# A change to a kernel

A Trainium2 kernel in Tile. Each change is traced through the code before it is run; then its result is given, and at the end why.

## The inputs

From the reference program:

~~~python
D_MODEL = 2048
BATCH = 1
SEQ = 256
DEPTH = 2
HEAD_DIM = 64
N_HEADS_A = D_MODEL // HEAD_DIM
N_KV_A = N_HEADS_A // 8
GROUP_A = N_HEADS_A // N_KV_A
N_HEADS_B = D_MODEL // HEAD_DIM
WINDOW = 128
BLOCK = 128
D_FF = 4 * D_MODEL
N_MIXERS = 2
N_A_LAYERS = (DEPTH + 1) // 2
N_B_LAYERS = DEPTH // 2
RMS_EPS = 1e-5
kernel_name = "hybrid_swa_sink_alibi_stickbreaking_sqrelu"
_drawn_inputs = setup_inputs
def setup_inputs(seed: int = 0) -> dict:
    key = jax.random.key(seed)
    ks = jax.random.split(key, 12)
    d = D_MODEL
    qkv_a = (N_HEADS_A + 2 * N_KV_A) * HEAD_DIM
    qkv_b = 3 * N_HEADS_B * HEAD_DIM
    x = jax.random.normal(ks[0], (BATCH, SEQ, d), jnp.float32)
    a_w_qkv = jax.random.normal(ks[1], (N_A_LAYERS, d, qkv_a), jnp.float32) * d ** -0.5
    a_w_o = jax.random.normal(ks[2], (N_A_LAYERS, N_HEADS_A * HEAD_DIM, d), jnp.float32) * (N_HEADS_A * HEAD_DIM) ** -0.5
    a_sinks = jax.random.normal(ks[3], (N_A_LAYERS, N_HEADS_A), jnp.float32) * 0.5
    b_w_qkv = jax.random.normal(ks[4], (N_B_LAYERS, d, qkv_b), jnp.float32) * d ** -0.5
    b_w_o = jax.random.normal(ks[5], (N_B_LAYERS, N_HEADS_B * HEAD_DIM, d), jnp.float32) * (N_HEADS_B * HEAD_DIM) ** -0.5
    norm_mix = 1.0 + 0.02 * jax.random.normal(ks[6], (DEPTH, d), jnp.float32)
    norm_mlp = 1.0 + 0.02 * jax.random.normal(ks[7], (DEPTH, d), jnp.float32)
    mlp_w_in = jax.random.normal(ks[8], (DEPTH, d, D_FF), jnp.float32) * d ** -0.5
    mlp_w_out = jax.random.normal(ks[9], (DEPTH, D_FF, d), jnp.float32) * D_FF ** -0.5
    final_norm = 1.0 + 0.02 * jax.random.normal(ks[10], (d,), jnp.float32)
    return {"x": x, "a_w_qkv": a_w_qkv, "a_w_o": a_w_o, "a_sinks": a_sinks,
            "b_w_qkv": b_w_qkv, "b_w_o": b_w_o, "norm_mix": norm_mix,
            "norm_mlp": norm_mlp, "mlp_w_in": mlp_w_in, "mlp_w_out": mlp_w_out,
            "final_norm": final_norm}
def setup_inputs(seed=0):
    import zlib
    import numpy as np
    out = dict(_drawn_inputs(seed))
    spreads = {}
    factors = {'norm_mix': 3.948, 'final_norm': 8.187, 'a_sinks': 5.729, 'norm_mlp': 3.301}
    for name, (base, spread) in spreads.items():
        noise = np.random.default_rng([zlib.crc32(name.encode()), seed]).standard_normal(out[name].shape)
        drawn = base * np.exp(spread * noise) if base else spread * noise
        out[name] = __import__('jax').numpy.asarray(drawn.astype(out[name].dtype))
    for name, factor in factors.items():
        out[name] = (out[name] * factor).astype(out[name].dtype)
    return out
~~~

## The kernel

This version passes the check below.

~~~python
import math
from collections import deque
from contextlib import ExitStack
import concourse.bass as bass
import concourse.tile as tile
from concourse import mybir
from concourse.masks import make_identity
from concourse._compat import with_exitstack
F32 = mybir.dt.float32
F32R = mybir.dt.float32r
AF = mybir.ActivationFunctionType
ALU = mybir.AluOpType
AX = mybir.AxisListType
ET = mybir.EngineType
P = 128
S = 256
D = 2048
HD = 64
NH = 32
NKV = 4
DFF = 8192
NDT = D // P
KC = 8
WC = 256
HALF = DFF // 2
EPS = 1e-5
BIG = 1e30
UK = 4
AHEAD = 4
PIECES = 1
RAWS = 3
class WeightStream:
    def __init__(self, nc, pool, specs):
        self.nc, self.pool, self.specs = nc, pool, specs
        self.raws, self.tiles, self.used, self.pieces, self.rest = [], [], 0, 0, None
        self.lead, self.place = 3, 0
    def transfers(self):
        if len(self.raws) < len(self.specs):
            raw = self.pool.tile([P, KC, WC], F32, name="wraw", bufs=RAWS)
            self.raws.append(raw)
            for place, src in self.specs[len(self.raws) - 1]:
                yield self.nc.sync.dma_start(out=place(raw), in_=src)
    def load(self):
        for _ in self.transfers():
            pass
    def split(self):
        nc = self.nc
        unit, piece = divmod(self.pieces, PIECES)
        if unit >= min(self.used + self.lead, len(self.specs) * KC // UK):
            return
        if piece == 0:
            self.tiles.append(self.pool.tile([P, 2, UK, WC], F32R, name="wsplit", bufs=AHEAD + 1))
        n = UK // PIECES
        c, t0 = divmod(unit * UK + piece * n, KC)
        raw, wt = self.raws[c][:, t0 : t0 + n], self.tiles[unit][:, :, piece * n : (piece + 1) * n]
        self.low()
        nc.scalar.copy(out=wt[:, 0], in_=raw)
        self.rest = raw, wt, t0 + n == KC
        self.pieces += 1
    def low(self):
        if self.rest:
            raw, wt, last = self.rest
            self.nc.vector.tensor_tensor(out=wt[:, 1], in0=raw, in1=wt[:, 0].bitcast(F32), op=ALU.subtract)
            self.rest = None
            if last:
                self.load()
    def tick(self):
        if self.place % 2 == 0:
            self.split()
        else:
            self.low()
        self.place += 1
    def next(self):
        self.used += 1
        self.place = 0
        while self.pieces < self.used * PIECES:
            self.split()
        if self.pieces == self.used * PIECES:
            self.low()
        return self.tiles[self.used - 1]
def plain(w, k0, c0):
    src = w[k0 * P : (k0 + KC) * P, c0 : c0 + WC].rearrange("(t p) c -> p t c", p=P)
    return [(lambda raw: raw, src)]
def in_parts(w, k0, c0):
    loads = []
    for t in range(0, KC, UK):
        src = w[(k0 + t) * P : (k0 + t + UK) * P, c0 : c0 + WC].rearrange("(t p) c -> p t c", p=P)
        loads.append((lambda raw, t=t: raw[:, t : t + UK], src))
    return loads
def query_pairs(w, k0, c0, c1):
    loads = []
    for u in range(2):
        for part, c in enumerate((c0, c1)):
            src = w[k0 * P : (k0 + KC) * P, c + u * HD : c + (u + 1) * HD].rearrange("(t p) c -> p t c", p=P)
            o = (2 * u + part) * HD
            loads.append((lambda raw, o=o: raw[:, :, o : o + HD], src))
    return loads
def paired_rows(w, gp, c0):
    loads = []
    for par in range(2):
        r0 = gp * 1024 + par * 512
        src = w[r0 : r0 + 512, c0 : c0 + WC].rearrange("(t d) c -> d t c", d=HD)
        loads.append((lambda raw, par=par: raw[par * HD : (par + 1) * HD], src))
    return loads
@with_exitstack
def trunk_kernel(ctx: ExitStack, tc, x, a_w_qkv, a_w_o, a_sinks, b_w_qkv, b_w_o, norm_mix, norm_mlp,
                 mlp_w_in, mlp_w_out, final_norm, out):
    nc = tc.nc
    x, out = x[0], out[0]
    wqa, woa, wqb, wob = a_w_qkv[0], a_w_o[0], b_w_qkv[0], b_w_o[0]
    halves = (0, KC)
    def columns(w):
        cs = range(0, D, WC)
        return [(k, c) for k in halves for c in cs[:2]] + [(k, c) for c in cs[2:] for k in halves]
    specs = [in_parts(wqa, 0, D), plain(wqa, KC, D)] + [plain(wqa, k, D + WC) for k in halves]
    for gp in range(2):
        for i in range(0, 8, 2):
            c0 = gp * 1024 + i * HD
            specs += [query_pairs(wqa, k, c0, c0 + 512) for k in halves]
    specs += [paired_rows(woa, k // KC, c0) for k, c0 in columns(woa)]
    def mlp_specs(l):
        r = []
        for hf in range(2):
            for c0 in range(hf * HALF, (hf + 1) * HALF, WC):
                r += [plain(mlp_w_in[l], k, c0) for k in halves]
            for c0 in range(0, D, WC):
                r += [plain(mlp_w_out[l], hf * 32 + k, c0) for k in range(0, 32, KC)]
        return r
    specs += mlp_specs(0)
    for c0 in range(0, D, WC):
        for base in (2 * D, D, 0):
            specs += [plain(wqb, k, base + c0) for k in halves]
    specs += [plain(wob, k, c0) for k, c0 in columns(wob)]
    specs += mlp_specs(1)
    const = ctx.enter_context(tc.tile_pool(name="const", bufs=1))
    stat = ctx.enter_context(tc.tile_pool(name="stat", bufs=1))
    wpool = ctx.enter_context(tc.tile_pool(name="wpool", bufs=3))
    psum = ctx.enter_context(tc.tile_pool(name="psum", bufs=1, space=bass.MemoryType.PSUM))
    ctx.enter_context(tc.manual_schedule(engines={ET.PE, ET.Activation, ET.DVE}))
    W = WeightStream(nc, wpool, specs)
    side = deque()
    def between():
        if side:
            for stage in side.popleft():
                stage()
        W.tick()
    def plan(*stages):
        for place, stage in stages:
            while len(side) <= place:
                side.append([])
            side[place].append(stage)
    def drain():
        while side:
            for stage in side.popleft():
                stage()
    def bank(tag, bufs):
        return psum.tile([P, 512], F32, name=tag, bufs=bufs)
    ident = const.tile([P, P], F32, name="ident")
    make_identity(nc, ident)
    ones = const.tile([P, P], F32, name="ones")
    nc.vector.memset(ones, 1.0)
    xT = const.tile([P, NDT, S], F32, name="xT")
    xg = const.tile([P, NDT, 2, S], F32R, name="xg")
    gains = const.tile([P, 5, NDT], F32, name="gains")
    def prep(gain, dts):
        g = [gains[:, gain, dt : dt + 1] for dt in dts]
        for n, dt in enumerate(dts):
            nc.scalar.activation(out=xg[:, dt, 0, :], in_=xT[:, dt, :], func=AF.Copy, scale=g[n])
        for n, dt in enumerate(dts):
            nc.vector.scalar_tensor_tensor(out=xg[:, dt, 1, :], in0=xT[:, dt, :], scalar=g[n],
                                           in1=xg[:, dt, 0, :].bitcast(F32), op0=ALU.mult, op1=ALU.subtract)
    def squares(dts, acc):
        sqs = [stat.tile([P, S], F32, name="sq", tag="ta", bufs=3) if dt else acc for dt in dts]
        def square():
            for sq, dt in zip(sqs, dts):
                nc.scalar.activation(out=sq, in_=xT[:, dt, :], func=AF.Square)
        def add():
            for sq, dt in zip(sqs, dts):
                if dt:
                    nc.vector.tensor_add(out=acc, in0=acc, in1=sq)
        plan((1, square), (2, add))
    def rsqrt(sums, n, name):
        v = stat.tile([P, n], F32, name=f"v{n}", tag="tb", bufs=3)
        nc.vector.tensor_scalar(out=v, in0=sums, scalar1=1.0 / D, scalar2=EPS, op0=ALU.mult, op1=ALU.add)
        s = stat.tile([P, n], F32, name=f"s{n}", tag="tb", bufs=3)
        nc.scalar.sqrt(s, v)
        nc.vector.reciprocal(out=s, in_=s)
        a = stat.tile([P, n], F32, name=f"a{n}", tag="tb", bufs=3)
        nc.vector.scalar_tensor_tensor(out=a, in0=s, scalar=-0.5, in1=s, op0=ALU.mult, op1=ALU.mult)
        nc.vector.tensor_mul(out=a, in0=a, in1=v)
        r = stat.tile([P, n], F32, name=name, bufs=2)
        nc.vector.scalar_tensor_tensor(out=r, in0=a, scalar=1.5, in1=s, op0=ALU.add, op1=ALU.mult)
        return r
    def row_scale(acc):
        b = bank("s", 4)
        nc.tensor.matmul(b[:, :S], lhsT=ones, rhs=acc, start=True, stop=True)
        return rsqrt(b[:, :S], S, "rbc")
    def col_scale(parts):
        b = bank("s", 4)
        for n, part in enumerate(parts):
            for tt in range(2):
                nc.tensor.matmul(b[:, 2 * tt : 2 * tt + 2], lhsT=part[:, tt * P : (tt + 1) * P], rhs=ones[:, :2],
                                 start=(n == tt == 0), stop=(n == len(parts) - 1 and tt == 1))
        return rsqrt(b[:, :4], 4, "rcol")
    def two_banks():
        return [bank("m", 4) for _ in range(2)]
    def chunk(banks, c, nk, act, one=False):
        for t in range(KC):
            kt = c * KC + t
            last = kt == nk - 1
            if t % UK == 0:
                wt = W.next()
            if one:
                for j in range(2):
                    wh, wl = [wt[:, u, t % UK, j * P : (j + 1) * P] for u in range(2)]
                    for n, (w, u) in enumerate(((wh, 0), (wh, 1), (wl, 0))):
                        nc.tensor.matmul(banks[j][:, :S], lhsT=w, rhs=act[:, kt, u, :], start=(kt == 0 and n == 0),
                                         stop=(last and n == 2))
            else:
                for u, cols in ((1, S), (0, 2 * S)):
                    for j in range(2):
                        nc.tensor.matmul(banks[j][:, :cols], lhsT=wt[:, u, t % UK, j * P : (j + 1) * P],
                                         rhs=act[:, kt, : cols // S, :], start=(kt == 0 and u == 1),
                                         stop=(last and u == 0), skip_group_check=True)
            between()
    def proj(nk, act, one=False):
        banks = two_banks()
        for c in range(nk // KC):
            chunk(banks, c, nk, act, one)
        return banks
    def proj_v(act):
        banks = two_banks()
        for kt in range(NDT):
            last = kt == NDT - 1
            if kt % UK == 0:
                wt = W.next()
            for u, cols in ((1, S), (0, 2 * S)):
                for tt in range(2):
                    nc.tensor.matmul(banks[tt][:, :cols], lhsT=act[:, kt, u, tt * P : (tt + 1) * P],
                                     rhs=wt[:, : cols // S, kt % UK, :], start=(kt == 0 and u == 1),
                                     stop=(last and u == 0), skip_group_check=True)
            between()
        return banks
    def summed(tmp, b, name="t"):
        low = stat.tile([P, S], F32, name="low", tag="ta", bufs=3)
        nc.scalar.copy(out=low, in_=b[:, S:])
        t = stat.tile([P, S], F32, name=name, tag="tb", bufs=3)
        nc.vector.tensor_add(out=t, in0=b[:, :S], in1=low)
        return t
    def split(hi, lo, src, wait=None):
        nc.scalar.copy(out=hi, in_=src)
        def low():
            nc.vector.tensor_tensor(out=lo, in0=src, in1=hi.bitcast(F32), op=ALU.subtract)
        if wait is None:
            low()
        else:
            plan((wait, low))
    def scaled(tmp, banks, r, name, one=False):
        ts = [b[:, :S] if one else summed(tmp, b) for b in banks]
        fs = [tmp.tile([P, S], F32, name=f"{name}f", bufs=2) for _ in ts]
        for f, t in zip(fs, ts):
            nc.vector.tensor_mul(out=f, in0=t, in1=r)
        hls = [tmp.tile([P, 2, S], F32R, name=f"{name}hl", bufs=2) for _ in ts]
        def parts():
            for f, hl in zip(fs, hls):
                split(hl[:, 0, :], hl[:, 1, :], f, 0)
        plan((0, parts))
        return list(zip(fs, hls))
    def residual(b, dt, one=False):
        if one:
            nc.vector.tensor_add(out=xT[:, dt, :], in0=b[:, :S], in1=xT[:, dt, :])
            return
        t = stat.tile([P, S], F32, name="res", tag="ta", bufs=3)
        nc.vector.tensor_add(out=t, in0=b[:, :S], in1=xT[:, dt, :])
        nc.vector.tensor_add(out=xT[:, dt, :], in0=b[:, S:], in1=t)
    def ended(banks, j, gain, acc):
        dts = (2 * j, 2 * j + 1)
        for b, dt in zip(banks, dts):
            residual(b, dt)
        prep(gain, dts)
        squares(dts, acc)
    def new_acc():
        return stat.tile([P, S], F32, name="acc", bufs=2)
    def pair_scores(qf, q, kf, k):
        heads = [(slice(hh * HD, (hh + 1) * HD), bank("s", 4)) for hh in range(2)]
        for n, (u, v) in enumerate(((0, 0), (1, 0), (0, 1))):
            for rows, b in heads:
                nc.tensor.matmul(b[:, :S], lhsT=q[rows, u, P:], rhs=k[rows, v, :], start=(n == 0), stop=(n == 2))
        for rows, b in heads:
            nc.tensor.matmul(b[:, S : S + P], lhsT=qf[rows, :P], rhs=kf[rows, :P], start=True, stop=True)
        return [b for _, b in heads]
    def transposed(p, hi, lo):
        b = bank("s", 4)
        for n, src in enumerate((p[:, S : S + P], p[:, 0:P], p[:, P:S])):
            nc.tensor.transpose(b[:, n * P : (n + 1) * P], src, ident)
        split(hi, lo, b[:, : 3 * P].rearrange("p (n q) -> p n q", n=3), 0)
    def out_proj(attnT, gain):
        acc = new_acc()
        first = [two_banks(), two_banks()]
        for c in range(2):
            for j in range(2):
                chunk(first[j], c, NDT, attnT)
                if c:
                    ended(first[j], j, gain, acc)
        for j in range(2, 8):
            ended(proj(NDT, attnT), j, gain, acc)
        return acc
    def rescale(acc, col=False):
        def row():
            scale["row"] = row_scale(acc)
        def column():
            scale["col"] = col_scale([acc])
        plan((9, row))
        if col:
            plan((10, column))
    def values_in(banks, vpad):
        rc = scale["col"]
        for tt, b in enumerate(banks):
            low = stat.tile([P, S], F32, name="low", tag="ta", bufs=3)
            nc.scalar.activation(out=low, in_=b[:, S:], func=AF.Copy, scale=rc[:, 2 * tt : 2 * tt + 1])
            vf = stat.tile([P, 2, 2, HD], F32, name="vf", tag="tb", bufs=3)
            nc.vector.scalar_tensor_tensor(out=vf.rearrange("p g u d -> p (g u d)"), in0=b[:, :S],
                                           scalar=rc[:, 2 * tt : 2 * tt + 1], in1=low, op0=ALU.mult, op1=ALU.add)
            plan((0, lambda tt=tt, vf=vf: split(vpad[:, 0, tt, :, 0::2, :], vpad[:, 1, tt, :, 0::2, :], vf, 0)))
    def query_scale():
        r8 = stat.tile([P, S], F32, name="r8")
        nc.vector.tensor_scalar_mul(out=r8, in0=scale["row"], scalar1=1.0 / math.sqrt(HD))
        return r8
    scale = {}
    with tc.tile_pool(name="attn_a", bufs=1) as tmp, ExitStack() as second:
        k = tmp.tile([P, 2, 2, S], F32R, name="ka")
        kf = tmp.tile([P, 2, S], F32, name="kfa")
        vpad = tmp.tile([P, 2, 2, 2, 3, HD], F32R, name="vpad")
        nc.gpsimd.memset(vpad.bitcast(F32), 0.0)
        sums = tmp.tile([P, 4], F32, name="sums")
        nc.gpsimd.memset(sums, 1.0)
        with tc.tile_pool(name="start", bufs=1) as start:
            xin = [start.tile([P, D], F32, name=f"xin{tt}") for tt in range(2)]
            norms = [norm_mix.rearrange("l (t p) -> (l t) p", p=P), norm_mlp.rearrange("l (t p) -> (l t) p", p=P),
                     final_norm.rearrange("(t p) -> t p", p=P)]
            grows = [start.tile([2 * NDT, P], F32, name="grow0"), start.tile([3 * NDT, P], F32, name="grow1")]
            first = W.transfers()
            for c0, c1 in ((0, 512), (512, 1024), (1024, D)):
                for tt in range(2):
                    nc.sync.dma_start(out=xin[tt][:, c0:c1], in_=x[tt * P : (tt + 1) * P, c0:c1])
                if c0 == 0:
                    nc.sync.dma_start(out=grows[0], in_=norms[0])
                next(first, None)
            nc.sync.dma_start(out=grows[1][: 2 * NDT], in_=norms[1])
            nc.sync.dma_start(out=grows[1][2 * NDT :], in_=norms[2])
            for _ in range(RAWS - 1):
                W.load()
            sinks = tmp.tile([P, NH], F32, name="sinks")
            nc.scalar.dma_start(out=sinks, in_=a_sinks.to_broadcast([P, NH]))
            nsinks = tmp.tile([P, NH], F32, name="nsinks")
            nc.gpsimd.tensor_scalar(out=nsinks, in0=sinks, scalar1=-1.0, scalar2=None, op0=ALU.mult)
            dist = tmp.tile([P, 3 * P], F32, name="dist")
            nc.gpsimd.iota(dist[:, :S], pattern=[[-1, S]], base=P, channel_multiplier=1,
                           allow_small_or_imprecise_dtypes=True)
            nc.gpsimd.affine_select(out=dist[:, :S], in_=dist[:, :S], pattern=[[-1, S]], compare_op=ALU.is_ge,
                                    fill=BIG, base=P, channel_multiplier=1)
            nc.gpsimd.affine_select(out=dist[:, :S], in_=dist[:, :S], pattern=[[1, S]], compare_op=ALU.is_gt,
                                    fill=BIG, base=0, channel_multiplier=-1)
            nc.gpsimd.tensor_copy(out=dist[:, S:], in_=dist[:, P:S])
            warm = start.tile([P, 1], F32, name="warm")
            nc.scalar.activation(out=warm, in_=ones[:, :1], func=AF.Copy)
            def gains_in(n):
                b = bank("s", 4)
                rows = grows[n].shape[0]
                nc.tensor.transpose(b[:, :rows], grows[n], ident[:rows, :rows])
                nc.vector.tensor_copy(out=gains[:, 2 * n : 2 * n + rows // NDT, :].rearrange("p l t -> p (l t)"),
                                      in_=b[:, :rows])
            def turn(dt):
                b = bank("s", 4)
                for tt in range(2):
                    nc.tensor.transpose(b[:, tt * P : (tt + 1) * P], xin[tt][:, dt * P : (dt + 1) * P], ident)
                g = gains[:, 0, dt : dt + 1]
                nc.scalar.activation(out=xg[:, dt, 0, :], in_=b[:, :S], func=AF.Copy, scale=g)
                if dt % 4 != 2:
                    nc.scalar.copy(out=xT[:, dt, :], in_=b[:, :S])
                def low():
                    nc.vector.scalar_tensor_tensor(out=xg[:, dt, 1, :], in0=b[:, :S], scalar=g,
                                                   in1=xg[:, dt, 0, :].bitcast(F32), op0=ALU.mult, op1=ALU.subtract)
                    if dt % 4 == 2:
                        nc.vector.tensor_copy(out=xT[:, dt, :], in_=b[:, :S])
                if dt < 4:
                    low()
                else:
                    plan((0, low))
            def token_squares(tt):
                junk = start.tile([P, D], F32, name="junk")
                nc.scalar.activation(out=junk, in_=xin[tt], func=AF.Square, accum_out=sums[:, 2 * tt : 2 * tt + 1])
            def token_scale():
                scale["col"] = rsqrt(sums, 4, "rcol")
            def spread():
                b = bank("s", 4)
                for tt in range(2):
                    diag = stat.tile([P, P], F32, name="diag", tag="tb", bufs=3)
                    nc.vector.tensor_scalar_mul(out=diag, in0=ident, scalar1=scale["col"][:, 2 * tt : 2 * tt + 1])
                    nc.tensor.matmul(b[:, tt * P : (tt + 1) * P], lhsT=ones, rhs=diag, start=(tt == 0), stop=(tt == 1))
                scale["row"] = stat.tile([P, S], F32, name="rbc", bufs=2)
                nc.scalar.copy(out=scale["row"], in_=b[:, :S])
            def keys_in():
                for gp, b in enumerate(keys):
                    t = summed(tmp, b)
                    nc.vector.tensor_mul(out=kf[:, gp, :], in0=t, in1=scale["row"])
                    plan((0, lambda gp=gp: split(k[:, gp, 0, :], k[:, gp, 1, :], kf[:, gp, :], 0)))
            gains_in(0)
            for dt in range(4):
                turn(dt)
            plan(*[(dt - 4, lambda dt=dt: turn(dt)) for dt in range(4, NDT)], (12, lambda: token_squares(0)))
            keys = proj(NDT, xg)
            W.lead = 3
            plan((5, lambda: token_squares(1)), (4, lambda: gains_in(1)), (6, token_scale), (12, spread), (12, keys_in))
            values_in(proj_v(xg), vpad)
            r8 = query_scale()
        attnT = second.enter_context(tc.tile_pool(name="attn_a_out", bufs=1)).tile([P, NDT, 2, S], F32R, name="attnT")
        def head_pair(gp, i, qf, q):
            heads = (gp * 16 + i, gp * 16 + 8 + i)
            st = {}
            blocks = (slice(0, S), slice(S, S + P))
            def scores():
                sc = st["sc"] = tmp.tile([P, 2, 3 * P], F32, name="sc", bufs=4)
                for hh, b in enumerate(pair_scores(qf, q, kf[:, gp, :], k[:, gp])):
                    nc.vector.scalar_tensor_tensor(out=sc[:, hh, :], in0=dist,
                                                   scalar=-(2.0 ** (-8.0 * (heads[hh] + 1) / NH)),
                                                   in1=b[:, : 3 * P], op0=ALU.mult, op1=ALU.add)
                mx = tmp.tile([P, 2, 3], F32, name="mx", bufs=2)
                nc.vector.tensor_reduce(out=mx, in_=sc.rearrange("p h (b k) -> p h b k", k=P), axis=AX.X, op=ALU.max)
                nc.vector.tensor_max(out=mx[:, :, 1], in0=mx[:, :, 0], in1=mx[:, :, 1])
                nm = st["nm"] = tmp.tile([P, 2, 2], F32, name="nm", bufs=4)
                es = st["es"] = tmp.tile([P, 2, 2], F32, name="es", bufs=4)
                snk = nsinks[:, heads[0] : heads[1] + 1 : 8].unsqueeze(2).to_broadcast([P, 2, 2])
                nc.vector.scalar_tensor_tensor(out=nm, in0=mx[:, :, 1:3], scalar=-1.0, in1=snk,
                                               op0=ALU.mult, op1=ALU.min)
                nc.vector.tensor_sub(out=es, in0=nm, in1=snk)
            def powers():
                sc, nm, es = st["sc"], st["nm"], st["es"]
                den = st["den"] = tmp.tile([P, 2, 2], F32, name="den", bufs=4)
                for hh in range(2):
                    for blk, cols in enumerate(blocks):
                        nc.scalar.activation(out=sc[:, hh, cols], in_=sc[:, hh, cols], func=AF.Exp,
                                             bias=nm[:, hh, blk : blk + 1], scale=1.0,
                                             accum_out=den[:, hh, blk : blk + 1])
                nc.scalar.activation(out=es, in_=es, func=AF.Exp)
            def total():
                den = st["den"]
                nc.vector.tensor_add(out=den, in0=den, in1=st["es"])
                nc.vector.reciprocal(out=den, in_=den)
            def normalise():
                sc, den = st["sc"], st["den"]
                for hh in range(2):
                    for blk, cols in enumerate(blocks):
                        nc.scalar.activation(out=sc[:, hh, cols], in_=sc[:, hh, cols], func=AF.Copy,
                                             scale=den[:, hh, blk : blk + 1])
            def turned(pTs, u, hh):
                transposed(st["sc"][:, hh, :], pTs[hh][:, 0, :, u, :], pTs[hh][:, 1, :, u, :])
            return (scores, powers, total, normalise), turned
        def values(pTs, gp, i):
            o = bank("s", 4)
            ops = []
            for hh in range(2):
                vs = [[vpad[:, part, kt, gp, hh : hh + 2, :] for kt in range(2)] for part in range(2)]
                ps = [pTs[hh][:, part].rearrange("p n u q -> p (n u q)") for part in range(2)]
                for v, p in ((0, 0), (0, 1), (1, 0)):
                    ops += [(o, vs[v][0], ps[p][:, : 2 * S]), (o[:, S:], vs[v][1], ps[p][:, 2 * S :])]
            ops[-2:] = ops[:-3:-1]
            for n, (out, v, p) in enumerate(ops):
                nc.tensor.matmul(out, lhsT=v, rhs=p, start=(n == 0), stop=(n == len(ops) - 1))
            hi, lo = [attnT[:, gp * 8 + i : gp * 8 + i + 2, part, :].rearrange("p u (n q) -> p u n q", n=2) for part in range(2)]
            split(hi, lo, o.rearrange("p (n u q) -> p u n q", n=2, u=2), 0)
        older = None
        for n in range(8):
            gp, i = n // 4, n % 4 * 2
            qs = scaled(tmp, proj(NDT, xg, True), r8, "q", True)
            pair = [head_pair(gp, i + u, *qs[u]) for u in range(2)]
            pTs = [tmp.tile([P, 2, 3, 2, P], F32R, name="pTa", bufs=2) for _ in range(2)]
            late = [lambda u=u, hh=hh, t=pair[u][1], pTs=pTs: t(pTs, u, hh) for u in range(2) for hh in range(2)]
            late.append(lambda pTs=pTs, gp=gp, i=i: values(pTs, gp, i))
            if older:
                plan(*zip((1, 1, 7, 8, 14) if n < 7 else (0, 3, 3, 6, 12), older))
            if n < 7:
                plan(*zip((2, 6, 7, 13), pair[0][0]), *zip((5, 9, 13, 14), pair[1][0]))
            else:
                plan(*zip((2, 3, 4, 6), pair[0][0]), *zip((3, 6, 8, 11), pair[1][0]), *zip((10, 12, 13, 13, 18), late))
            older = late
        W.lead = 2
        acc = out_proj(attnT, 2)
    def mlp(layer, next_gain, acc):
        W.lead = AHEAD
        rescale(acc)
        with tc.tile_pool(name=f"mlp{layer}", bufs=1) as tmp:
            h = tmp.tile([P, 32, 2, S], F32R, name="h")
            for hf in range(2):
                for j in range(16):
                    banks = proj(NDT, xg)
                    for u in range(2):
                        t = summed(tmp, banks[u])
                        nc.vector.scalar_tensor_tensor(out=t, in0=t, scalar=0.0, in1=scale["row"], op0=ALU.max, op1=ALU.mult)
                        sq = stat.tile([P, S], F32, name="hsq", tag="tb", bufs=3)
                        nc.scalar.activation(out=sq, in_=t, func=AF.Square)
                        split(h[:, 2 * j + u, 0, :], h[:, 2 * j + u, 1, :], sq)
                if hf == 1:
                    acc = new_acc()
                for j in range(8):
                    if next_gain == 4 and hf == 1 and j == 7:
                        return acc, h
                    banks = proj(32, h)
                    if hf == 0:
                        for u in range(2):
                            residual(banks[u], 2 * j + u)
                    elif next_gain < 4:
                        ended(banks, j, next_gain, acc)
                    else:
                        for u in range(2):
                            residual(banks[u], 2 * j + u)
                        squares((2 * j, 2 * j + 1), acc)
                        for u in range(2):
                            plan((4 + 2 * u, finish(2 * j + u)))
        return acc
    def finish(dt):
        g = stat.tile([P, S], F32, name="xgain", tag="tb", bufs=3)
        nc.scalar.activation(out=g, in_=xT[:, dt, :], func=AF.Copy, scale=gains[:, 4, dt : dt + 1])
        def turned():
            b = bank("s", 4)
            for tt in range(2):
                nc.tensor.transpose(b[:, tt * P : (tt + 1) * P], g[:, tt * P : (tt + 1) * P], ident)
            nc.scalar.copy(out=xT[:, dt, :], in_=b[:, :S])
        return turned
    acc = mlp(0, 1, acc)
    W.lead = 4
    rescale(acc, col=True)
    with tc.tile_pool(name="attn_b", bufs=1) as tmp:
        later = tmp.tile([P, 2, P], F32, name="later")
        nc.gpsimd.memset(later, 0.0)
        nc.gpsimd.affine_select(out=later, in_=later, pattern=[[0, 2], [-1, P]], compare_op=ALU.is_gt,
                                fill=-BIG, base=0, channel_multiplier=1)
        attnT = tmp.tile([P, NDT, 2, S], F32R, name="attnT")
        vpads = [tmp.tile([P, 2, 2, 2, 3, HD], F32R, name=f"vpad{n}") for n in range(2)]
        rest = tmp.tile([P, S + P + 2], F32, name="rest")
        nc.gpsimd.memset(rest, 1.0)
        for n in range(2):
            nc.gpsimd.memset(vpads[n].bitcast(F32), 0.0)
        def head_pair(j, u, kt, qt):
            st = {}
            def scores():
                for hh, b in enumerate(pair_scores(qt[0], qt[1], kt[0], kt[1])):
                    nc.vector.tensor_add(out=b[:, P : 3 * P], in0=b[:, P : 3 * P], in1=later.rearrange("p u k -> p (u k)"))
                    st[hh] = b
            def gates():
                for hh in range(2):
                    b = st[hh]
                    beta = tmp.tile([P, 3 * P], F32, name="beta", bufs=4)
                    nc.scalar.activation(out=beta, in_=b[:, : 3 * P], func=AF.Sigmoid)
                    keep = tmp.tile([P, 3 * P], F32, name="keep", bufs=4)
                    nc.scalar.activation(out=keep, in_=b[:, : 3 * P], func=AF.Sigmoid, scale=-1.0)
                    st[hh] = beta, keep
            def stick(hh):
                beta, keep = st[hh]
                for c0, n, o in ((0, S, 0), (S, P, S + 1)):
                    rev = keep[:, c0 : c0 + n][:, ::-1]
                    nc.vector.tensor_tensor_scan(out=rest[:, o : o + n][:, ::-1], data0=rev, data1=rev, initial=1.0,
                                                 op0=ALU.mult, op1=ALU.bypass)
                    nc.vector.tensor_mul(out=beta[:, c0 : c0 + n], in0=beta[:, c0 : c0 + n],
                                         in1=rest[:, o + 1 : o + 1 + n])
            def turned(hh):
                beta = st[hh][0]
                st[hh] = tmp.tile([P, 2, 3 * P], F32R, name="pT", bufs=4)
                transposed(beta, *[st[hh][:, part, :].rearrange("p (n q) -> p n q", n=3) for part in range(2)])
            def values():
                o = bank("s", 4)
                ov = o.rearrange("p (u q) -> p u q", u=2)
                for hh in range(2):
                    p = st[hh]
                    v = [[vpads[j % 2][:, part, kt, u, hh : hh + 2, :] for kt in range(2)] for part in range(2)]
                    nc.tensor.matmul(o, lhsT=v[0][0], rhs=p[:, :, 0:S], start=(hh == 0), stop=False)
                    nc.tensor.matmul(ov[:, :, P:], lhsT=v[0][1], rhs=p[:, :, S:], start=False, stop=False)
                    nc.tensor.matmul(o[:, :S], lhsT=v[1][0], rhs=p[:, 0, 0:S], start=False, stop=False)
                    nc.tensor.matmul(o[:, P:S], lhsT=v[1][1], rhs=p[:, 0, S:], start=False, stop=(hh == 1))
                low = stat.tile([P, S], F32, name="low", tag="ta", bufs=3)
                nc.scalar.copy(out=low, in_=o[:, S:])
                t = stat.tile([P, S], F32, name="values", tag="tb", bufs=3)
                plan((0, lambda: nc.vector.tensor_add(out=t, in0=o[:, :S], in1=low)),
                     (1, lambda: split(attnT[:, 2 * j + u, 0, :], attnT[:, 2 * j + u, 1, :], t, 0)))
            return scores, gates, lambda: stick(0), lambda: stick(1), lambda: turned(0), lambda: turned(1), values
        for j in range(8):
            vpad = vpads[j % 2]
            values_in(proj_v(xg), vpad)
            if j == 0:
                r, r8 = scale["row"], query_scale()
            ks = scaled(tmp, proj(NDT, xg), r, "k")
            qs = scaled(tmp, proj(NDT, xg), r8, "q")
            a, b = [head_pair(j, u, ks[u], qs[u]) for u in range(2)]
            if j < 7:
                plan(*zip((3, 5, 9, 10, 12, 13, 20), a), *zip((4, 9, 12, 12, 18, 20, 24), b))
            else:
                plan(*zip((3, 5, 5, 6, 11, 12, 16), a), *zip((3, 5, 7, 9, 15, 16, 18), b))
        acc = out_proj(attnT, 3)
    acc, h = mlp(1, 4, acc)
    banks = two_banks()
    for c in range(3):
        chunk(banks, c, 32, h, True)
    drain()
    wts = [W.next() for _ in range(KC // UK)]
    parts, turns = [acc], []
    for u, b in enumerate(banks):
        dt = NDT - 2 + u
        for t in range(KC):
            wh, wl = [wts[t // UK][:, n, t % UK, u * P : (u + 1) * P] for n in range(2)]
            for n, (w, v) in enumerate(((wh, 0), (wh, 1), (wl, 0))):
                nc.tensor.matmul(b[:, :S], lhsT=w, rhs=h[:, 3 * KC + t, v, :], start=False,
                                 stop=(t == KC - 1 and n == 2))
        residual(b, dt, True)
        sq = stat.tile([P, S], F32, name="sq", tag="ta", bufs=3)
        nc.scalar.activation(out=sq, in_=xT[:, dt, :], func=AF.Square)
        parts.append(sq)
        turns.append(finish(dt))
    rc = col_scale(parts)
    for turned in turns:
        turned()
    for tiles in (slice(0, 4), slice(4, NDT)):
        for tt in range(2):
            y = xT[:, tiles, tt * P : (tt + 1) * P]
            if tt:
                nc.scalar.activation(out=y, in_=y, func=AF.Copy, scale=rc[:, 2 * tt : 2 * tt + 1])
            else:
                nc.vector.tensor_scalar_mul(out=y, in0=y, scalar1=rc[:, 2 * tt : 2 * tt + 1])
            nc.sync.dma_start(out=out[tt * P : (tt + 1) * P].rearrange("t (d p) -> t d p", p=P)[:, tiles], in_=y)
_INS = ["x", "a_w_qkv", "a_w_o", "a_sinks", "b_w_qkv", "b_w_o", "norm_mix", "norm_mlp", "mlp_w_in", "mlp_w_out",
        "final_norm"]
_OUTS = [((1, S, D), "float32")]
def kernel(**inputs):
    import numpy as _np
    import concourse.bacc as _bacc
    import concourse.tile as _tile
    from concourse import mybir as _mybir
    from concourse.bass_utils import run_bass_kernel_spmd as _run
    nc = _bacc.Bacc("TRN2", target_bir_lowering=False, num_devices=1)
    arrays, args = {}, []
    for name in _INS:
        a = _np.ascontiguousarray(inputs[name])
        arrays[f"in_{name}_dram"] = a
        args.append(nc.dram_tensor(f"in_{name}_dram", a.shape, _mybir.dt.from_np(a.dtype), kind="ExternalInput").ap())
    for i, (shape, dtype) in enumerate(_OUTS):
        dt = _mybir.dt.from_np(_np.dtype(dtype))
        args.append(nc.dram_tensor(f"out_{i}_dram", shape, dt, kind="ExternalOutput").ap())
    with _tile.TileContext(nc) as tc:
        trunk_kernel(tc, *args)
    r = _run(nc, [arrays], core_ids=[0])
    got = tuple(r.results[0][f"out_{i}_dram"] for i in range(len(_OUTS)))
    return got[0]
~~~

## The check

Each version is built for the chip and then run in the instruction-level simulator with its race detector on. The run must end, and the outputs must be finite and agree with the reference within bounds. A version can fail by a data race, a semaphore race, a deadlock, NaN or inf, wrong values, a read of memory that it has not written, or a refusal by the build. The simulator fills memory that was never written with NaN and refuses most reads of bytes that still belong to an earlier tile. Tile gives a tile its slot at its first write; tiles of one tag take their slots in the order in which the code first writes them, while other ready work may be reordered; a deadlock over slots is found when the kernel is built.

## Change 1, to the kernel above

~~~diff
--- before.py
+++ after.py
@@ -204,10 +204,10 @@
         return rsqrt(b[:, :4], 4, "rcol")
     def two_banks():
         return [bank("m", 4) for _ in range(2)]
-    def chunk(banks, c, nk, act, one=False):
+    def chunk(banks, c, nk, act, one=False, rowwise=False):
+        begun = set()
         for t in range(KC):
             kt = c * KC + t
-            last = kt == nk - 1
             if t % UK == 0:
                 wt = W.next()
             if one:
@@ -215,18 +215,27 @@
                     wh, wl = [wt[:, u, t % UK, j * P : (j + 1) * P] for u in range(2)]
                     for n, (w, u) in enumerate(((wh, 0), (wh, 1), (wl, 0))):
                         nc.tensor.matmul(banks[j][:, :S], lhsT=w, rhs=act[:, kt, u, :], start=(kt == 0 and n == 0),
-                                         stop=(last and n == 2))
-            else:
+                                         stop=(kt == nk - 1 and n == 2))
+            elif rowwise:
                 for u, cols in ((1, S), (0, 2 * S)):
                     for j in range(2):
                         nc.tensor.matmul(banks[j][:, :cols], lhsT=wt[:, u, t % UK, j * P : (j + 1) * P],
                                          rhs=act[:, kt, : cols // S, :], start=(kt == 0 and u == 1),
-                                         stop=(last and u == 0), skip_group_check=True)
+                                         stop=(kt == nk - 1 and u == 0), skip_group_check=True)
+            else:
+                n = t % UK
+                for m in (2 * n, 2 * n + 1):
+                    r, short = m // UK, kt - n + m % UK
+                    for u, j, cols in ((1, r, S), (0, 1 - r, 2 * S)):
+                        nc.tensor.matmul(banks[j][:, :cols], lhsT=wt[:, u, short % UK, j * P : (j + 1) * P],
+                                         rhs=act[:, short, : cols // S, :], start=(j, kt < UK) not in begun and kt < UK,
+                                         stop=(kt - n + UK == nk and m == 2 * UK - 1), skip_group_check=True)
+                        begun.add((j, kt < UK))
             between()
-    def proj(nk, act, one=False):
+    def proj(nk, act, one=False, rowwise=False):
         banks = two_banks()
         for c in range(nk // KC):
-            chunk(banks, c, nk, act, one)
+            chunk(banks, c, nk, act, one, rowwise)
         return banks
     def proj_v(act):
         banks = two_banks()
@@ -299,11 +308,11 @@
         first = [two_banks(), two_banks()]
         for c in range(2):
             for j in range(2):
-                chunk(first[j], c, NDT, attnT)
+                chunk(first[j], c, NDT, attnT, rowwise=True)
                 if c:
                     ended(first[j], j, gain, acc)
         for j in range(2, 8):
-            ended(proj(NDT, attnT), j, gain, acc)
+            ended(proj(NDT, attnT, rowwise=True), j, gain, acc)
         return acc
     def rescale(acc, col=False):
         def row():
~~~

### Trace

1. The diff, hunk by hunk.
   - `chunk` gains `rowwise` and a per-call set `begun`, and drops `last`.
   - The `one` branch spells out `kt == nk - 1`.
   - The old two-part loop moves under `elif rowwise`.
   - A new `else` reorders the matmuls of one `UK` unit over `banks[0]`, `banks[1]` (tag "m"), `wt` (tag "wsplit") and `act`.
   - `proj` passes `rowwise` on.
   - `out_proj` asks for `rowwise=True` in both of its calls.
   - No tile, tag or semaphore is added.

2. Names. `last` was read in `chunk` only in the two matmul branches, and both now say `kt == nk - 1`; `proj_v` keeps its own. The final `chunk(banks, c, 32, h, True)` and `proj(NDT, xg, True)` bind `True` to `one`. Inside the new branch `n`, `m`, `r` and `short` are local. Nothing is left undefined.

3. Coverage of one unit, base kt = 0, `n = t % UK`.
   - n=0 gives m=0,1: r=0, short=0,1.
   - n=1 gives m=2,3: r=0, short=2,3.
   - n=2 gives m=4,5: r=1, short=0,1.
   - n=3 gives m=6,7: r=1, short=2,3.

   Each m issues (u=1, j=r, 256 columns) and (u=0, j=1-r, 512 columns). Bank 0 thus gets low weights for shorts 0..3 in n=0,1 and high weights for 0..3 in n=2,3; bank 1 gets them the other way round. Each (short, u, j) occurs exactly once: 16 matmuls per unit, as before. For base 12, `kt - n` is 12 at each t, so shorts are 12..15. The weight index `short % UK` is 0..3, matching `wt`.

4. Start flags. Could a second start wipe a partial sum? At kt=0, m=0 the key (0, True) is absent: start on `banks[0][:, :256]`. Next (1, True) is absent: start on `banks[1]`, all 512. Both keys are then present, so m=1..7 have start False. At kt=4..7 the key is (j, False), absent at first, but `and kt < UK` is False. For c=1 (kt≥8) a fresh `begun` changes nothing for the same reason. There is one start per bank per group.

5. Bank 0's upper half. After the start on 256 columns, shorts 0..3 add into columns 0..255. At m=4 a 512-column matmul without start arrives at kt=2. Is columns 256..511 stale? The Trainium skill's PSUM page says a first matmul clears the written bits of the whole 2 KiB bank on the quadrants written, and a later matmul overwrites where the bit is clear and adds where it is set. All 128 partitions are written, so columns 0..255 add and 256..511 overwrite. No other writer of that bank comes between. Bank 1 starts on all 512 columns, and its low products then add on 0..255. Both sums are right.

6. Stop flags. `kt - n + UK == nk` holds in the last unit (12+4=16, or 28+4=32), and m=7 stops bank 1 on 256 columns and bank 0 on 512. Could the partial stop on bank 1 upset readers of `b[:, S:]`? The PSUM page says the last-matmul flag has no observable effect. As to the group check, `skip_group_check=True` is given, and attention B's `values` stops on `o[:, P:S]` while all of `o` is read afterwards, even with the check on. The partial stop therefore does not separate the new form from an accepted one.

7. Reads ahead of writes. The new branch reads `act` earlier: at kt=4q it reads 4q, 4q+1, and at kt=4q+1 it reads 4q+2, 4q+3. The tight case is `keys = proj(NDT, xg)`, where `turn(dt)` is planned at place dt-4 and its `low` at place 0 after that pop. So the high part of dt is written in the `between()` after kt=dt-4 and the low part in the one after kt=dt-3. `side.popleft()` has removed the current entry, so the place-0 plan lands in the next one.
   - Shorts 0..3: `turn` and `low` ran before the call.
   - kt=4 reads 4 and 5; low of 5 came after kt=2.
   - kt=5 reads 6 and 7; low of 7 came after kt=4, just before.
   - kt=9 reads 10 and 11; low of 11 came after kt=8.
   - kt=13 reads 14 and 15; low of 15 came after kt=12.

   The margin at each unit's second trip is zero trips, but the write precedes the read in the traced order, so Tile sees a true dependency.

8. Can that zero margin deadlock under `manual_schedule`? At kt=9 PE waits for DVE's `low(11)`. That needs ACT's scaled copy and PE's transposes of `turn(11)`, both issued after kt=7, earlier on PE's queue. The bank "s" slot with 4 buffers was freed by the reads of `turn(7)`, earlier still. DVE's preceding work there is `W.low`, needing raw DMA and an ACT copy whose wsplit slot depends on earlier units only. No cycle forms.

9. Other callers of the new branch. In `mlp`, `proj(NDT, xg)` follows `ended`, whose `prep` writes both parts at once, for every j. `proj(32, h)` follows all 16 trips that write `h` with an immediate `split`. In attention B the k and q projections read `xg`, finished in layer 0's MLP. `attnT`, written by planned stages, is read only with `rowwise=True`, the old order. So no caller reads an unwritten short.

10. Weights and slots. `W.next()` still runs at t=0 and t=4 and emits the low part before use; high and low of all four shorts are complete, since a piece covers the unit. Reads of a unit still end at its fourth trip. With lead at most 4, index used+3 takes the slot of index used-2, already fully read in the trace. The number of `between()` calls per chunk stays 8, so every planned place stands. First writes remain bank 0 then bank 1, keeping the tag "m" order.

11. Hardware operands. Shapes stay 128x128 stationary with 256 or 512 moving columns, F32R, within a bank. Only TensorE writes between start and evacuation, and `summed` or `residual` reads come after the traced last writes, so bank dependencies cover them.

12. Weighing. No fault was met. The riskiest new access is the keys projection's read of `act[:, 4q+3]` at kt=4q+1; it is closed by `plan((0, low))` with `dt - 4` placement, which writes the low part one trip earlier. The next riskiest, bank 0's late first write of columns 256..511, is closed by the single start in that bank. The forecast is a pass.

Verdict before the run: it passes the check (chance of passing: 93 in 100).

### Result

The version passed the check. It also gave the right result on a Trainium2 chip.

## Why change 1 passed

A near version read memory that it had not written, or went out of bounds:

~~~text
RuntimeError: Attempt to read data for sbuf tensor attnT_9133 (id: 949) accessed memory that's potentially conflicting with
  - h_3136 (line 496, id: 316)
~~~

From that version to this one:

~~~diff
--- before.py
+++ after.py
@@ -205,5 +205,5 @@
     def two_banks():
         return [bank("m", 4) for _ in range(2)]
-    def chunk(banks, c, nk, act, one=False):
+    def chunk(banks, c, nk, act, one=False, rowwise=False):
         begun = set()
         for t in range(KC):
@@ -217,4 +217,10 @@
                         nc.tensor.matmul(banks[j][:, :S], lhsT=w, rhs=act[:, kt, u, :], start=(kt == 0 and n == 0),
                                          stop=(kt == nk - 1 and n == 2))
+            elif rowwise:
+                for u, cols in ((1, S), (0, 2 * S)):
+                    for j in range(2):
+                        nc.tensor.matmul(banks[j][:, :cols], lhsT=wt[:, u, t % UK, j * P : (j + 1) * P],
+                                         rhs=act[:, kt, : cols // S, :], start=(kt == 0 and u == 1),
+                                         stop=(kt == nk - 1 and u == 0), skip_group_check=True)
             else:
                 n = t % UK
@@ -224,11 +230,11 @@
                         nc.tensor.matmul(banks[j][:, :cols], lhsT=wt[:, u, short % UK, j * P : (j + 1) * P],
                                          rhs=act[:, short, : cols // S, :], start=(j, kt < UK) not in begun and kt < UK,
-                                         stop=(kt - n + UK == nk and m == (2 * UK - 1 if j == 0 else UK - 1) and u == 0), skip_group_check=True)
+                                         stop=(kt - n + UK == nk and m == 2 * UK - 1), skip_group_check=True)
                         begun.add((j, kt < UK))
             between()
-    def proj(nk, act, one=False):
+    def proj(nk, act, one=False, rowwise=False):
         banks = two_banks()
         for c in range(nk // KC):
-            chunk(banks, c, nk, act, one)
+            chunk(banks, c, nk, act, one, rowwise)
         return banks
     def proj_v(act):
@@ -303,9 +309,9 @@
         for c in range(2):
             for j in range(2):
-                chunk(first[j], c, NDT, attnT)
+                chunk(first[j], c, NDT, attnT, rowwise=True)
                 if c:
                     ended(first[j], j, gain, acc)
         for j in range(2, 8):
-            ended(proj(NDT, attnT), j, gain, acc)
+            ended(proj(NDT, attnT, rowwise=True), j, gain, acc)
         return acc
     def rescale(acc, col=False):
~~~

The easiest break is `out_proj` in attention B. The last head pair is planned at `(3, 5, 7, 9, 15, 16, 18)`, so its `values` runs in the `between()` after kt=10 of `first[0]`: places 0 to 15 are spent on the c=0 chunks of both bank pairs. Its add follows kt=11, the high part of `attnT[:, 15]` follows kt=12, and the low part, which `split(..., t, 0)` defers once more, follows kt=13.

The row order reads short 15 at kt=15, so the bytes exist. The new order reads shorts 14 and 15 at kt=13, before that trip's `between()`, so `attnT[:, 15, 1]` would be read one stage early. `chunk(first[j], c, NDT, attnT, rowwise=True)` prevents it. The near version had no such branch, and its message names a read of `attnT_9133` in bytes still belonging to `h_3136`. The message gives no index or instruction; short 15's low part is likely. Attention A's `attnT` comes before any `h` is made.

The deciding rule is the check's: most reads of bytes that still belong to an earlier tile are refused. The other new-order callers hold: for units 1 to 3 of the keys, low(4q+3) follows kt=4q, and unit 0 is written before the call; `prep` and the MLP's `split` finish before their readers.

The trace in hindsight. Step 9 decided it: `attnT`, written by planned stages, keeps the old order; step 7's count closed the other planned writer, `xg`. False: step 7, "The margin at each unit's second trip is zero trips": this holds for units 1 to 3 only; shorts 2 and 3 are ready before kt=0. Step 9 left uncounted how late `attnT` is written: the low part of short 15 follows kt=13, which fits the old order and not the new. The result settles the doubts on bank 0's late start of columns 256..511 and the partial stops, in simulator and on chip. No step rested on left-out lines.

To carry over. When a matmul loop is reordered to read activation tiles earlier within a unit, count for each caller the trip after which every planned stage writes its last part, including stages that plan further stages.
